# A change to a kernel

A Trainium2 kernel in Tile for eight cores. Each change is traced through the code before it is run; then its result is given, and at the end why.

## The inputs

From the reference program:

~~~python
D_MODEL = 1024
BATCH = 1
SEQ = 512
DEPTH = 2
GRID_W = 64
CTX_LEN = 256
Q_BLOCK = 128
ROPE_BASE = 10000.0
EPS = 1e-6
A_HEADS = 4
A_HD = 64
A_VD = 2 * A_HD
B_HEADS = 8
B_NOPE = 64
B_ROPE = 32
B_QK = B_NOPE + B_ROPE
B_VD = 64
B_QLORA = 384
B_KVLORA = 256
POOL_WINDOWS = (2, 4, 8, 16)
POOL_GROUP = 128
C_WIDTH = len(POOL_WINDOWS) * POOL_GROUP
D_WIDTH = 512
N_BRANCH = 4
BRANCH_W = 512
D_FF = 4 * D_MODEL
IN_SIZES = (2 * A_HEADS * A_HD, 2 * A_HEADS * A_HD, A_HEADS * A_VD,
            B_QLORA, B_KVLORA, B_ROPE,
            C_WIDTH,
            D_WIDTH, D_WIDTH, D_WIDTH,
            N_BRANCH * D_MODEL)
D_IN = sum(IN_SIZES)
kernel_name = 'hybrid_parallel_gated_diffusion_block'
_drawn_inputs = setup_float32
def setup_float32(seed: int = 0) -> dict:
    key = jax.random.key(0)
    ks = jax.random.split(key, 26)
    f32 = jnp.float32
    def nrm(k, shape, scale):
        return jax.random.normal(k, shape, f32) * scale
    def gain(k, shape, noise=0.05):
        return 1.0 + nrm(k, shape, noise)
    return {
        'x': nrm(ks[0], (BATCH, SEQ, D_MODEL), 1.0),
        'c': nrm(ks[1], (BATCH, D_MODEL), 1.0),
        'ctx': nrm(ks[2], (BATCH, CTX_LEN, D_MODEL), 1.0),
        'c_ctx': nrm(ks[3], (D_MODEL,), 1.0),
        'w_mod': nrm(ks[4], (DEPTH, D_MODEL, 6 * D_MODEL), D_MODEL ** -0.5),
        'b_mod': nrm(ks[5], (DEPTH, 6 * D_MODEL), 0.02),
        'g_norm1': gain(ks[6], (DEPTH, D_MODEL)),
        'g_norm2': gain(ks[7], (DEPTH, D_MODEL)),
        'w_in': nrm(ks[8], (DEPTH, D_MODEL, D_IN), D_MODEL ** -0.5),
        'gq_a': gain(ks[9], (DEPTH, A_HD)),
        'gk_a': gain(ks[10], (DEPTH, A_HD)),
        'lam_a': nrm(ks[11], (DEPTH, 4, A_HD), 0.1),
        'g_sub_a': gain(ks[12], (DEPTH, A_VD)),
        'g_cq': gain(ks[13], (DEPTH, B_QLORA)),
        'w_uq': nrm(ks[14], (DEPTH, B_QLORA, B_HEADS * B_QK), B_QLORA ** -0.5),
        'g_ckv': gain(ks[15], (DEPTH, B_KVLORA)),
        'w_ukv': nrm(ks[16], (DEPTH, B_KVLORA, B_HEADS * (B_NOPE + B_VD)), B_KVLORA ** -0.5),
        'gq_b': gain(ks[17], (DEPTH, B_QK)),
        'gk_b': gain(ks[18], (DEPTH, B_QK)),
        'w_pool': nrm(ks[19], (DEPTH, len(POOL_WINDOWS), POOL_GROUP, POOL_GROUP), POOL_GROUP ** -0.5),
        's_pool': gain(ks[20], (DEPTH, C_WIDTH), 0.1),
        'w_conv': nrm(ks[21], (DEPTH, 3, D_WIDTH), 3 ** -0.5),
        'w_branch': nrm(ks[22], (DEPTH, N_BRANCH, BRANCH_W, D_MODEL), BRANCH_W ** -0.5),
        'w_o': nrm(ks[23], (DEPTH, D_MODEL, D_MODEL), D_MODEL ** -0.5),
        'w_ff1': nrm(ks[24], (DEPTH, D_MODEL, D_FF), D_MODEL ** -0.5),
        'w_ff2': nrm(ks[25], (DEPTH, D_FF, D_MODEL), D_FF ** -0.5),
    }
def setup_float32(seed=0):
    import zlib
    import numpy as np
    out = dict(_drawn_inputs(seed))
    spreads = {}
    factors = {'gq_a': 8.0,
     'gk_a': 8.0,
     'lam_a': 3.855,
     'g_sub_a': 4.611,
     'g_cq': 8.0,
     'g_ckv': 8.0,
     'gq_b': 8.0,
     'gk_b': 8.0}
    for name, (base, spread) in spreads.items():
        noise = np.random.default_rng([zlib.crc32(name.encode()), seed]).standard_normal(out[name].shape)
        drawn = base * np.exp(spread * noise) if base else spread * noise
        out[name] = jnp.asarray(drawn.astype(out[name].dtype))
    for name, factor in factors.items():
        out[name] = (out[name] * factor).astype(out[name].dtype)
    return out
def setup_inputs():
    return {k: jnp.asarray(v).astype(jnp.bfloat16) for k, v in setup_float32(0).items()}
~~~

## The kernel

This version passes the check below. Parts that the changes do not touch are left out, as marked.

~~~python
import math
import numpy as np
import concourse.bass as bass
from concourse import mybir
from concourse.kernels.custom_comms import mesh
F32 = mybir.dt.float32
F16 = mybir.dt.float16
BF16 = mybir.dt.bfloat16
ACT = mybir.ActivationFunctionType
ALU = mybir.AluOpType
AX = mybir.AxisListType
G8 = [list(range(8))]
# ... lines 13 to 70 left out
def kernel(tc, ins, outs):
    nc = tc.nc
    V, S, P, T = nc.vector, nc.scalar, nc.gpsimd, nc.tensor
# ... lines 74 to 79 left out
    with contextlib.ExitStack() as st:
        st.enter_context(tc.manual_schedule(engines={mybir.EngineType.SP, mybir.EngineType.Pool}))
        cp = st.enter_context(tc.sbuf_pool(name="const", bufs=1))
# ... lines 83 to 85 left out
        sm = st.enter_context(tc.sbuf_pool(name="small", bufs=3))
# ... lines 87 to 90 left out
        def big(which=None):
            if which is None:
                which = order[0][turn[0] % len(order[0])]
                turn[0] += 1
            return pb.tile([128, 1024], F32, tag="p" + which, name="big")
        def tpt():
            return pt.tile([128, 1024], F16, tag="tp", name="tp")
        def tps():
            return pt.tile([128, 512], F32, tag="tp", name="tps")
        def keep_warm(n, tag):
            pw = big(tag)
            for _ in range(n):
                T.matmul(pw[:, 0:512].rearrange("p (a b) -> p a b", a=4), lhsT=ones[:], rhs=ones[:].unsqueeze(1).to_broadcast([128, 4, 128]), start=True, stop=True)
        def kp(a):
            return a.rearrange("(k p) n -> p k n", p=128)
        def load_mod(l, W, eng, dep=None):
            hs = []
            wmd = kp(ins["w_mod"][l])
            for i, tag in enumerate(("e1a", "e1b")):
                wm = ap.tile([128, 4, 768], BF16, tag=tag, name="wmod")
                if dep is not None and i == 0:
                    P.tensor_copy(wm[0:1, 0, 0:1], dep)
                for k in range(0, 4, 2):
                    eng.dma_start(out=wm[:, k:k + 2], in_=wmd[:, 4 * i + k:4 * i + k + 2])
                hs.append(wm)
# ... lines 116 to 126 left out
        def load_qkv(l, W, eng, a, b, step=4):
            src = kp(ins["w_in"][l])
            for k in range(0, 8, step):
                eng.dma_start(out=W["qkv"][:, k:k + step, a:b], in_=src[:, k:k + step, a:b])
# ... lines 131 to 143 left out
        def load_u(l, W, eng, dep=None):
            wu = ap.tile([128, 4352], BF16, tag="R8", name="wu")
            if dep is not None:
                P.tensor_copy(wu[0:1, 0:1], dep)
            wuq = wu[:, 0:2304].rearrange("p (k n) -> p k n", k=3)
            wukv = wu[:, 2304:4352].rearrange("p (k n) -> p k n", k=2)
# ... lines 150 to 159 stand in the diff
            for i, off in enumerate((O_PC, O_PX, O_PB) if part == 1 else ()):
                eng.dma_start(out=w2[:, :, 128 + 64 * i:192 + 64 * i], in_=src[:, :, bass.ds(pid * 64 + off, 64)])
            for n in ((2, 3, 0, 1) if part == 2 else ()):
                eng.dma_start(out=w2[:, :, 320 + 128 * n:448 + 128 * n], in_=src[:, :, bass.ds(pid * 128 + (O_G + 1024 * n), 128)])
        def load_p2_small(l, W):
            wpl = ap.tile([128, 64], BF16, tag="wpool", name="wpool")
            nc.sync.dma_start(out=wpl[:], in_=ins["w_pool"][l, 0])
            W["pool"] = wpl
            spl = ap.tile([64, 1], BF16, tag="spool", name="spool")
            nc.sync.dma_start(out=spl[:], in_=ins["s_pool"][l, bass.ds(pid * 64, 64)].unsqueeze(1), allow_slow_non_contiguous=True)
            W["spool"] = spl
            wcv = ap.tile([128, 3], BF16, tag="wconv", name="wconv")
            nc.sync.dma_start(out=wcv[64:128, :], in_=ins["w_conv"][l].rearrange("a c -> c a"), allow_slow_non_contiguous=True)
            W["conv"] = wcv
        def load_br(l, W, eng):
            wbr = ins["w_branch"][l]
            wbA = ap.tile([128, 4, 128], BF16, tag="wbA", name="wbA")
            eng.dma_start(out=wbA[:], in_=wbr[0].rearrange("(k p) d -> p k d", p=128))
            wbB = ap.tile([128, 4, 128], BF16, tag="wbB", name="wbB")
            eng.dma_start(out=wbB[:], in_=wbr[1].rearrange("(k p) d -> p k d", p=128))
            wbC = ap.tile([128, 8, 128], BF16, tag="wbC", name="wbC")
            eng.dma_start(out=wbC[0:64], in_=wbr[2].rearrange("(k p) d -> p k d", p=64))
            eng.dma_start(out=wbC[64:128], in_=wbr[3].rearrange("(k p) d -> p k d", p=64))
            W["bA"], W["bB"], W["bC"] = wbA, wbB, wbC
        def load_wo(l, W, eng):
            wo = ap.tile([128, 8, 1024], BF16, tag="R16", name="wo")
            for k in range(0, 8, 2):
                eng.dma_start(out=wo[:, k:k + 2], in_=kp(ins["w_o"][l])[:, k:k + 2])
            W["o"] = wo
        def load_f1(l, W, eng):
            w1 = ap.tile([128, 8, 512], BF16, tag="R13", name="wf1")
            for k in range(0, 8, 4):
                eng.dma_start(out=w1[:, k:k + 4], in_=kp(ins["w_ff1"][l])[:, k:k + 4])
            W["f1"] = w1
        def load_f2(l, W, eng, dep):
            wf2 = ap.tile([128, 4, 1024], BF16, tag="R8", name="wf2")
            P.tensor_copy(wf2[0:1, 0, 0:1], dep)
            for k in range(0, 4, 2):
                eng.dma_start(out=wf2[:, k:k + 2], in_=kp(ins["w_ff2"][l])[:, k:k + 2])
            W["f2"] = wf2
        W, Wn = {}, {}
        cc = cp.tile([128, 2, 8], BF16, name="cc")
        nc.sync.dma_start(out=cc[:, 0, :], in_=ins["c"][0].rearrange("(k p) -> p k", p=128), allow_slow_non_contiguous=True)
        nc.sync.dma_start(out=cc[:, 1, :], in_=ins["c_ctx"][:].rearrange("(k p) -> p k", p=128), allow_slow_non_contiguous=True)
        x0 = cp.tile([96, 1024], BF16, name="x0")
# ... lines 205 to 208 left out
        ident = cp.tile([128, 128], F16, name="ident")
        nc.sync.dma_start(out=ident[:], in_=id_d[:, :])
        new_qkv(W)
        src0 = kp(ins["w_in"][0])
# ... lines 213 to 218 stand in the diff
        cth = cp.tile([128, 2, 8], F32, name="cth")
        S.activation(cth[:], cc[:], ACT.Exp, scale=-1.0)
        csl = cp.tile([128, 2, 8], F32, name="csl")
        V.tensor_scalar(cth[:], cth[:], 1.0, None, ALU.add)
# ... lines 223 to 227 left out
        def rstd_act(out, src, parts, g, scale, mid=None):
            lnv = sm.tile([128, 32], F32, tag="rs_l", name="rs_l")
            S.activation(lnv[0:parts, 0:g], src, ACT.Ln, scale=scale, bias=eps[0:parts])
            S.activation(out, lnv[0:parts, 0:g], ACT.Exp, scale=-0.5)
        def mods_own(W):
# ... lines 233 to 237 left out
            mown = sm.tile([128, 6, 2], F32, tag="mown", name="mown")
            msum = sm.tile([128, 6, 2], F32, tag="msum", name="msum")
            pvv = ps[:, 0:24].rearrange("p (i b h) -> p i b h", i=6, b=2)
            V.tensor_copy(mown[:], pvv[:, :, :, 0])
            V.tensor_tensor(msum[:], mown[:], pvv[:, :, :, 1], ALU.add)
            V.tensor_tensor(mown[:], msum[:], W["bmod"][:].unsqueeze(2).to_broadcast([128, 6, 2]), ALU.add)
            return mown
        def mods_gather(l, W, mown):
# ... lines 246 to 249 left out
            for z, i in ((0, 1), (1, 4)):
                tmp = sm.tile([128, 8, 2], F32, tag="ab_t", name="ab_t")
                V.tensor_scalar(tmp[:], mv[:, i], 1.0, None, ALU.add)
                V.tensor_tensor(AB[:, z], tmp[:], W["gn"][:, z, :].unsqueeze(2).to_broadcast([128, 8, 2]), ALU.mult)
            return mv, AB
        def gt_rep(mv, z):
            i = (2, 5)[z]
            rep = t1_.tile([128, 8, 96], F16, tag="xn", name="mrep")
            sc = (0.5, 1.0)[z]
            P.tensor_scalar(rep[:, :, 0:64], mv[:, i, :, 0:1].to_broadcast([128, 8, 64]), sc, None, ALU.mult)
            P.tensor_scalar(rep[:, :, 64:96], mv[:, i, :, 1:2].to_broadcast([128, 8, 32]), sc, None, ALU.mult)
            return rep
        def gt_mm(rep, z, gt, tag):
            pg = big(tag)
            for k in range(8):
                T.matmul(pg[0:96, k * 128:(k + 1) * 128], lhsT=rep[:, k, :], rhs=ident[:], start=True, stop=True)
            S.copy(gt[:, z, 0:512], pg[0:96, 0:512])
            V.tensor_copy(gt[:, z, 512:1024], pg[0:96, 512:1024])
        def row_rstd(xh, nt):
            scr = t1_.tile([96, 1024], F16, tag="xn", name="sqscr")
            ss = sm.tile([128, 3], F32, tag="ss1", name="ss1")
# ... lines 271 to 310 left out
        def gate_load(dst, dep):
            P.tensor_copy(dst, dep)
        gate_load(W["qkv"][0:1, 4, 1536:1537], mods[0][1][0:1, 0, 0, 0:1])
        nc.sync.dma_start(out=W["qkv"][:, 4:8, 1536:2208], in_=src0[:, 4:8, 1536:2208])
        load_qkv(0, W, nc.sync, 0, 1024, 2)
        rope = cp.tile([96, 192], F32, name="rope")
# ... lines 317 to 319 left out
        for l in range(2):
# ... lines 321 to 323 left out
            NT = 768 if L0 else 512
# ... lines 325 to 330 left out
            hg = ap.tile([128, 8, 8 * nt], F16, tag="R16", name="hg")
            hLo = hx = None
            if L0:
# ... lines 334 to 339 left out
                ph = big("C")
# ... lines 341 to 344 left out
                for k0 in (0, 4):
                    ks = slice(k0, k0 + 4)
                    t = tp_.tile([128, 4, 96], F32, tag="h0_t", name="h0_t")
                    for a, b, c in ((0, 64, 0), (64, 96, 1)):
                        n = b - a
                        V.tensor_tensor(t[:, :, a:b], pv[:, ks, a:b], AB[:, 0, ks, c:c + 1].to_broadcast([128, 4, n]), ALU.mult)
                        V.tensor_tensor(t[:, :, a:b], t[:, :, a:b], mv[:, 0, ks, c:c + 1].to_broadcast([128, 4, n]), ALU.add)
                    S.copy(hT[:, ks, :], t[:])
                    (P if k0 == 0 else V).tensor_tensor(hLo[:, ks, :], t[:], hT[:, ks, :], ALU.subtract)
                mesh.tile_mesh_allgather_device(tc, hg[:], hT[:].rearrange("p k c -> p (k c)"), "R p f -> S p R f", replica_groups=G8)
                load_p2(0, W, nc.sync, 0)
                load_qkv(0, W, nc.sync, 1024, 1536, 4)
                load_u(0, W, nc.sync)
                load_p2(0, W, nc.sync, 1)
                load_p2(0, W, nc.sync, 2)
                load_p2_small(0, W)
                load_br(0, W, nc.sync)
                band = ap.tile([128, 5, 128], F16, tag="band", name="band")
                nc.sync.dma_start(out=band[:], in_=band_d[bass.ds(pid, 1)].rearrange("a p j t -> (a p) j t"))
            else:
# ... lines 365 to 378 stand in the diff
            P.tensor_tensor(S2[:, :, 32:64], rope[:, 96:128].unsqueeze(1).to_broadcast([96, 2, 32]), gb2[:, :, 0:32], ALU.mult)
            CB = ap.tile([96, 2, 32], F32, tag="CB", name="CB")
            SB = ap.tile([96, 2, 32], F32, tag="SB", name="SB")
            for z, o in ((0, 192), (1, 288)):
                P.tensor_tensor(CB[:, z], rope[:, 128:160], gb[:, o:o + 32], ALU.mult)
                P.tensor_tensor(SB[:, z, 0:16], rope[:, 160:176], gb[:, o + 16:o + 32], ALU.mult)
                P.tensor_tensor(SB[:, z, 16:32], rope[:, 176:192], gb[:, o:o + 16], ALU.mult)
            gnp = ap.tile([96, 64], F32, tag="gnp", name="gnp")
            P.tensor_tensor(gnp[:], gb[:, 128:192], gb[:, 224:288], ALU.mult)
            lp = ap.tile([128, 2, 64], F32, tag="lamp", name="lamp")
            ltv = W["lam"][:].rearrange("p (a b) -> p a b", a=4)
            P.tensor_tensor(lp[:], ltv[:, 0:4:2, :], ltv[:, 1:4:2, :], ALU.mult)
            ls = sm.tile([128, 2], F32, tag="lams", name="lams")
            V.reduce_sum(ls[:], lp[:], AX.X)
            le = sm.tile([128, 2], F32, tag="lame", name="lame")
            S.activation(le[:], ls[:], ACT.Exp)
            nlam = sm.tile([128, 1], F32, tag="nlam", name="nlam")
            V.tensor_tensor(nlam[:], le[:, 1:2], le[:, 0:1], ALU.subtract)
# ... lines 397 to 402 stand in the diff
                n = b - a
                for k in range(8):
                    T.matmul(ps[0:96, 0:n], lhsT=hT[:, k, :], rhs=wq[:, k, a:b], start=(k == 0), stop=(k == 7 and not lo))
# ... lines 406 to 408 left out
            def colproj(ps, c0, c1, po=0, ks=range(8)):
                m = c1 - c0
                for k in ks:
                    T.matmul(ps[po:po + m, 0:512], lhsT=w2[:, k, c0:c1], rhs=hgv[:, :, k, 0:64], start=(k == 0), stop=(k == 7))
                    if L0:
                        T.matmul(ps[po:po + m, 512:768], lhsT=w2[:, k, c0:c1], rhs=hgv[:, :, k, 64:96], start=(k == 0), stop=(k == 7))
# ... lines 415 to 418 left out
                QA, KA, EA = 0, 32, 128
                QB, KB, EB = 0, 64, 256
            exsA = ap.tile([128, 8, EA], F16, tag="e1a", name="exsA")
# ... lines 422 to 429 stand in the diff
                own_proj(p1[:, 512:1024], O_CKV, O_CKV + 288, L0)
                p2 = big("B")
                own_proj(p2[:, 0:512], O_KA, O_KA + 512, L0)
                own_proj(p2[:, 512:1024], O_QA, O_QA + 512, L0)
                sqt = ap.tile([96, 1024], F32, tag="t6", name="sqt")
                ss3 = sm.tile([96, 3], F32, tag="ss3", name="ss3")
                for j, (a, b) in enumerate(((0, 384), (512, 768), (768, 800))):
                    S.activation(sqt[:, a:b], p1[0:96, a:b], ACT.Square, scale=(b - a) ** -0.5, accum_out=ss3[:, j:j + 1])
                rs3 = sm.tile([96, 3], F32, tag="rs3", name="rs3")
                rstd_act(rs3[:], ss3[:], 96, 3, 1.0)
                lat16 = ap.tile([96, nhl, 640], F16, tag="mprod", name="lat16")
                if L0:
                    latn = ap.tile([96, 640], F32, tag="qBg", name="latn")
                    for (a, b, o, j) in ((0, 384, 0, 0), (512, 768, 384, 1)):
                        V.scalar_tensor_tensor(latn[:, o:o + b - a], p1[0:96, a:b], rs3[:, j:j + 1], gb[:, 320 + o:320 + o + b - a], ALU.mult, ALU.mult)
                        S.copy(lat16[:, 0, o:o + b - a], latn[:, o:o + b - a])
# ... lines 446 to 450 left out
                kr = sm.tile([96, 3, 32], F32, tag="kr", name="kr")
# ... lines 452 to 454 left out
                krt = sm.tile([96, 2, 32], F16, tag="krt", name="krt")
                P.tensor_tensor(kr[:, 2], kr[:, 0], kr[:, 1], ALU.add)
                P.tensor_copy(krt[:, 0], kr[:, 2])
                if L0:
                    P.tensor_tensor(krt[:, 1], kr[:, 2], krt[:, 0], ALU.subtract)
                for z in range(nhl):
                    P.tensor_copy(kB[:, :, z, 64:96], krt[:, z:z + 1, :].to_broadcast([96, 8, 32]))
                uc = ap.tile([128, 774], F32, tag="uc", name="uc")
                P.memset(uc[64:128, :], 0.0)
# ... lines 464 to 467 left out
                        j = z * 5 + i
                        T.transpose(tl[:, j * 96:(j + 1) * 96], lat16[:, z, i * 128:(i + 1) * 128], ident96)
                S.copy(latT[:], tl[:, 0:5 * nhl * 96].rearrange("p (j c) -> p j c", c=96))
# ... lines 471 to 480 stand in the diff
                V.tensor_tensor(v1, p2v, C2[:].unsqueeze(2).to_broadcast([96, 2, 8, 64]), ALU.mult)
                V.tensor_tensor(v2[:, :, :, 0:32], p2v[:, :, :, 32:64], S2[:, :, 0:32].unsqueeze(2).to_broadcast([96, 2, 8, 32]), ALU.mult)
                V.tensor_tensor(v2[:, :, :, 32:64], p2v[:, :, :, 0:32], S2[:, :, 32:64].unsqueeze(2).to_broadcast([96, 2, 8, 32]), ALU.mult)
# ... lines 484 to 486 left out
                pq = big("A")
# ... lines 488 to 492 left out
                S.copy(vsv[:, :, 0, 0:128], pv3)
                P.tensor_copy(vsv[:, :, 1, 0:128], vsv[:, :, 0, 0:128])
                pk = big("B")
# ... lines 496 to 501 left out
                pu = big("C")
                colproj(pu, 0, 128)
                rsb = rsA16[:].unsqueeze(2).to_broadcast([96, 16, 64])
                w1_ = tt1.rearrange("p (g d) -> p g d", d=64)
                w2_ = tt2.rearrange("p (g d) -> p g d", d=64)
                V.tensor_tensor(tt1, tt1, tt2, ALU.add)
                kqA = ap.tile([96, 2048 if L0 else 1024], F16, tag="x1", name="kqA")
                if L0:
# ... lines 510 to 513 left out
                    S.copy(kA[:, :, 0], kv_)
                    S.copy(qA[:, :, 0], w2_[:, 8:16])
# ... lines 516 to 521 left out
                ssB = sm.tile([96, 24], F32, tag="ssB", name="ssB")
# ... lines 523 to 529 left out
                u16 = ap.tile([128, NT], F16, tag="yB", name="u16")
                S.copy(u16[:], pu[:, 0:NT])
                S.copy(vsv[:, :, 0, 128:256], pk[0:96, 512:1024].rearrange("p (h d) -> p h d", d=128))
                P.tensor_copy(vsv[:, :, 1, 128:256], vsv[:, :, 0, 128:256])
                rsB = sm.tile([96, 24], F32, tag="rsB", name="rsB")
                lnB = sm.tile([96, 24], F32, tag="lnB", name="lnB")
                def rstdB():
                    S.activation(lnB[:, 0:16], ssB[:, 0:16], ACT.Ln, scale=1.0 / 64, bias=eps[0:96])
                    S.activation(lnB[:, 16:24], ssB[:, 16:24], ACT.Ln, scale=1.0 / 32, bias=eps[0:96])
                    S.activation(rsB[:], lnB[:], ACT.Exp, scale=-0.5)
# ... lines 540 to 542 left out
                for hp in range(2):
# ... lines 544 to 553 left out
                    for hh in range(2):
# ... lines 555 to 558 left out
                        else:
                            S.copy(dst, sr)
# ... lines 561 to 563 left out
                if L0:
# ... lines 565 to 567 left out
                    for m in range(2):
                        qd = exsA[:, :, QA + 48 * m:QA + 48 * m + 48].rearrange("p (h s) c -> p h s c", s=2)
                        S.copy(qd[:, :, :, 0:32], tqv[:, :, m, 0:64].rearrange("p h (s c) -> p h s c", s=2))
                        S.copy(qd[:, :, :, 32:48], tqv[:, :, m, 64:96].rearrange("p h (s c) -> p h s c", s=2))
# ... lines 572 to 578 left out
                vd = ap.tile([128, 6, 256], F16, tag="vd", name="vd")
                mesh.tile_mesh_alltoall_device(tc, vd[:], vs[:], "R (t p) S f -> S (R p) t f", sizes={"p": 16, "t": 6}, replica_groups=G8)
                pc_ = big("C")
                colproj(pc_, 128, 256)
# ... lines 583 to 588 stand in the diff
                r1 = tt2[:, 0:256].rearrange("p (h d) -> p h d", d=32)
                r2 = tt2[:, 256:512].rearrange("p (h d) -> p h d", d=32)
                for half in range(2):
# ... lines 592 to 595 left out
                    if L0:
                        S.copy(qB[:, hs, 0, 0:64], b1[:, hs])
# ... lines 598 to 601 left out
                S.copy(pcs[64:128, 0:NT], pc_[0:64, 0:NT])
# ... lines 603 to 605 left out
                pbp = big("A")
                colproj(pbp, 256, 320, 64)
                segs = [(0, 512, 1)] + ([(512, 768, 515)] if L0 else [])
                if L0:
                    V.tensor_tensor(b2, b2, gnb, ALU.mult)
                    S.copy(kB[:, :, 0, 0:64], b2)
                    V.tensor_tensor(r1, r1, r2, ALU.add)
                    V.tensor_tensor(r2, r1, rrb, ALU.mult)
                    V.tensor_tensor(kB[:, :, 1, 0:64], b2, kB[:, :, 0, 0:64], ALU.subtract)
                    S.copy(qB[:, :, 0, 64:96], r2)
                else:
                    V.tensor_tensor(kB[:, :, 0, 0:64], b2, gnb, ALU.mult)
                    V.tensor_tensor(r1, r1, r2, ALU.add)
                    V.tensor_tensor(qB[:, :, 0, 64:96], r1, rrb, ALU.mult)
                for a, b, o in segs:
                    V.tensor_tensor(uc[64:128, o:o + b - a], pcs[64:128, a:b], pc_[64:128, a:b], ALU.mult)
# ... lines 622 to 625 left out
                S.copy(d16[:], pd[:, 0:ntile * 64].rearrange("p (t c) -> p t c", c=64))
                S.preload_act_table_set("exp_and_others")
                qb = 48 if L0 else 32
                for hp in range(2):
# ... lines 630 to 635 left out
                    cpy = V.tensor_copy if hp else S.copy
                    cpy(dst[:, :, 0], src)
                    cpy(dst[:, :, 1], src)
                th = ap.tile([128, 4, NT], F16, tag="t6", name="th")
                def gate(n, tag, ks=range(8)):
                    pg = big(tag)
                    colproj(pg, 320 + 128 * n, 448 + 128 * n, 0, ks)
                    rest = range(ks[-1] + 1, 8)
                    return (lambda: colproj(pg, 320 + 128 * n, 448 + 128 * n, 0, rest)) if len(rest) else None, lambda: S.activation(th[:, n, :], pg[:, 0:NT], ACT.Tanh, scale=0.5)
                g2b, g2 = gate(2, "C", range(4))
                for hp in range(2):
# ... lines 647 to 651 left out
                    for s_ in range(2):
                        cpy = V.tensor_copy if hp else S.copy
# ... lines 654 to 656 left out
                exB = ap.tile([96, 8, EB], F16, tag="e2b", name="exB")
# ... lines 658 to 660 left out
                py = big("B")
# ... lines 662 to 671 left out
                _, g3 = gate(3, "C")
                ycp = ap.tile([128, NT], F16, tag="ycp", name="ycp")
                spf = sm.tile([64, 1], F32, tag="spf", name="spf")
                V.tensor_copy(spf[:], W["spool"][:])
                S.activation(ycp[0:64, :], py[0:64, 0:NT], ACT.Copy, scale=spf[:])
                g3()
                wcf = sm.tile([128, 3], F32, tag="wcf", name="wcf")
                V.tensor_copy(wcf[64:128], W["conv"][64:128])
                cacc = ap.tile([128, 768], F32, tag="mprod", name="cacc")
                cac2 = ap.tile([128, 768], F32, tag="macc", name="cac2")
                for a, b, o in segs:
                    n = b - a
                    V.tensor_scalar(cacc[64:128, a:b], uc[64:128, o:o + n], wcf[64:128, 1:2], None, ALU.mult)
                    V.scalar_tensor_tensor(cac2[64:128, a:b], uc[64:128, o - 1:o - 1 + n], wcf[64:128, 0:1], cacc[64:128, a:b], ALU.mult, ALU.add)
                    V.scalar_tensor_tensor(cacc[64:128, a:b], uc[64:128, o + 1:o + 1 + n], wcf[64:128, 2:3], cac2[64:128, a:b], ALU.mult, ALU.add)
                V.tensor_tensor(ycp[64:128, :], cacc[64:128, 0:NT], pbp[64:128, 0:NT], ALU.mult)
                nA = 384 if L0 else 256
                yg = ap.tile([128, 8 * (NT + 2 * nA)], F16, tag="R34", name="yg")
# ... lines 690 to 696 stand in the diff
                qBg = ap.tile([96, 2, nhl, nA], F16, tag="qBg", name="qBg")
                qAg = ap.tile([128, nhl, nA], F16, tag="qAg", name="qAg")
                for m in range(nhl):
                    cpy = P.tensor_copy if m else V.tensor_copy
# ... lines 701 to 703 left out
                for hh in range(2):
                    cpy = P.tensor_copy if hh else V.tensor_copy
# ... lines 706 to 713 left out
                def merge(n, first, last, tag):
                    box = {}
                    mms = []
                    for a, b, ta, tb_ in msx:
                        if n < 2:
                            ygn, wbn = (ygA, W["bA"]) if n == 0 else (ygB, W["bB"])
                            for h in range(4):
                                if a == 0:
                                    rhs = ygn[:, 2 * h:2 * h + 2, 0:256].rearrange("p s (r i) -> p r s i", i=32)
                                else:
                                    rhs = ygn[:, 2 * h:2 * h + 2, 256:384].rearrange("p s (r i) -> p r s i", i=16)
                                mms.append((a, b, wbn[:, h, :], rhs, h == 0, h == 3))
                        else:
                            rows = slice(0, 64) if n == 2 else slice(64, 128)
                            for r in range(8):
                                mms.append((a, b, W["bC"][rows, r, :], ygc[rows, r, a:b], r == 0, r == 7))
                    def mm(part):
                        if "pp" not in box:
                            box["pp"] = big(tag)
                        for a, b, w, rhs, st_, sp_ in part:
                            T.matmul(box["pp"][:, a:b], lhsT=w, rhs=rhs, start=st_, stop=sp_)
                    def tail():
                        pp = box["pp"]
                        if first:
# ... lines 738 to 744 stand in the diff
                        for a, b, ta, tb_ in msx:
                            w = tb_ - ta
                            V.tensor_tensor(ms[:, :, ta:tb_], macc[:, a:b].rearrange("p (r i) -> p r i", i=w), mprod[:, a:b].rearrange("p (r i) -> p r i", i=w), ALU.add)
                    tail.is_tail = True
                    return [(lambda part=mms[i:i + 4]: mm(part)) for i in range(0, len(mms), 4)] + [tail]
                def max_exp(ps, nk, scale, pout):
                    mx = sm.tile([128, 1], F32, tag="mx", name="mx")
                    V.reduce_max(mx[:], ps[:, 0:nk], AX.X)
                    nb = sm.tile([128, 1], F32, tag="nb", name="nb")
                    V.tensor_scalar(nb[:], mx[:], -scale, None, ALU.mult)
                    sden = sm.tile([128, 1], F32, tag="sden", name="sden")
                    S.activation(pout[:, 0:nk], ps[:, 0:nk], ACT.Exp, scale=scale, bias=nb[:], accum_out=sden[:])
                    return sden
                def diag(sden, second):
                    rd = sm.tile([128, 1], F32, tag="rd", name="rd")
# ... lines 760 to 766 left out
                def ptrans(pairs, nkt, dsts):
                    step = 3 if nkt == 6 else 2
                    for g, t0 in enumerate(range(0, nkt, step)):
# ... lines 770 to 774 left out
                        if g == 0:
                            S.copy(dsts(t0, step), src)
# ... lines 777 to 779 left out
                def scoreA(co, a, m):
                    ps = big()
                    qs = slice(256, 384) if co else slice(a * 128, a * 128 + 128)
                    for c0, c1, ka, kb in SEG[co]:
                        if L0:
                            for z in range(2):
                                kz = KA + (m * 2 + z) * 96
                                T.matmul(ps[:, c0:c1], lhsT=qAg[:, m, qs], rhs=exA[:, :, kz + ka:kz + kb].rearrange("p r (t i) -> p t r i", i=16), start=(z == 0), stop=(z == 1))
                        else:
                            rows = slice(m * 64, m * 64 + 64)
                            T.matmul(ps[:, c0:c1], lhsT=qAg[rows, 0, qs],
                                     rhs=exA[rows, :, KA + ka:KA + kb].rearrange("p r (t i) -> p t r i", i=16), start=True, stop=True)
                    nk = 256 if co else 768
                    pe = tp_.tile([128, 768], F16, tag="peA%d" % m, name="peA")
                    return lambda: (pe, max_exp(ps, nk, 0.125, pe))
                def scoreB(co, a, hh):
                    ps = big()
                    qs = slice(256, 384) if co else slice(a * 128, a * 128 + 128)
                    pairs = ((0, 0), (0, 1), (1, 0)) if L0 else ((0, 0),)
                    for c0, c1, ka, kb in SEG[co]:
                        for i, (zq, zk) in enumerate(pairs):
                            kz = KB + (hh * nhl + zk) * 96
                            T.matmul(ps[:, c0:c1], lhsT=qBg[:, hh, zq, qs], rhs=exB[:, :, kz + ka:kz + kb].rearrange("p r (t i) -> p t r i", i=16), start=(i == 0), stop=(i == len(pairs) - 1))
# ... lines 803 to 818 left out
                def endA1():
# ... lines 820 to 824 left out
                    S.copy(yAu[:, 0:nA], po[:, 0:nA])
                    eA["po"] = yAu
                    eA["sq"] = sqA
                def endA2():
                    po = tps()
                    T.matmul(po[:, 0:nA], lhsT=ones[:], rhs=eA["sq"][:, 0:nA], start=True, stop=True)
                    rA = ap.tile([128, 2, 384], F32, tag="uc", name="rA")
                    S.activation(rA[:, 0, 0:nA], po[:, 0:nA], ACT.Ln, scale=1.0 / 128, bias=eps[:])
                    S.activation(rA[:, 1, 0:nA], rA[:, 0, 0:nA], ACT.Exp, scale=-0.5)
# ... lines 834 to 837 left out
                def endB(hh):
# ... lines 839 to 841 left out
                    S.copy(yB[rows, :], po[rows, 0:nA])
# ... lines 843 to 849 left out
                tiles = [("A", co, a, m) for co, a in cos for m in range(2)] + [("B", co, a, hh) for hh in range(2) for co, a in cos]
                n_t = len(tiles)
                gt = ap.tile([96, 2, 1024], F16, tag="gt", name="gt")
                reps = [gt_rep(mv, 0)]
                load_f2(l, W, nc.sync, ygc[0:1, 0, 0:1])
                load_f1(l, W, nc.sync)
                load_wo(l, W, nc.sync)
# ... lines 857 to 863 stand in the diff
                soon = []
                started = [False]
                defer = []
                for i in range(n_t + 2):
# ... lines 868 to 879 stand in the diff
                        defer.pop(0)()
                    if 1 <= i <= n_t:
                        kind, co, a, x = tiles[i - 1]
                        dgs[i - 1] = diag(sc[i - 1][1], x if kind == "A" else 0)
                    if i >= 2:
                        kind, co, a, x = tiles[i - 2]
                        nkt = 2 if co else 6
                        if kind == "A":
                            if x == 1:
                                ptrans([(sc[j][0], dgs[j]) for j in (i - 3, i - 2)], nkt, dA(co, a))
                                if (co, a) == cos[-1]:
                                    soon += [endA1, endA2, endA3, lambda: started.__setitem__(0, True)]
                        else:
                            ptrans([(sc[i - 2][0], dgs[i - 2])], nkt, dB(co, a, x))
                            if (co, a) == cos[-1]:
                                if x == 0:
                                    soon.append(lambda: endB(0))
                                else:
                                    while soon:
                                        soon.pop(0)()
# ... lines 900 to 911 stand in the diff
                    fill.pop(0)()
                while fillA:
                    fillA.pop(0)()
                gt_mm(reps[1], 1, gt, "B")
                for f in merge(1, False, True, "A"):
                    f()
                keep_warm(8, "C")
            mr = ap.tile([128, 8, nt], F16, tag="qBmr", name="mr")
            mesh.tile_mesh_alltoall_device(tc, mr[:], ms[:], "R p S f -> S p R f", replica_groups=G8)
            if L0:
                load_mod(1, Wn, nc.sync, mr[0:1, 0, 0:1])
                load_mod_small(1, Wn)
                new_qkv(Wn)
# ... lines 925 to 928 left out
            for j, (c0, c1) in enumerate(((0, 512), (512, 768), (768, 1024))):
                pw = tps()
                for k in range(8):
# ... lines 932 to 937 stand in the diff
            def send_h2(g):
                mesh.tile_mesh_allgather_device(tc, hg2[:, g], h2[:, 4 * g:4 * g + 4].rearrange("p k c -> p (k c)"), "R p f -> S p R f", replica_groups=G8)
            modulate16(x1, rs, mv, AB, 1, 3, nt, h2, after=send_h2)
            h2v = hg2[:].rearrange("p g r (k c) -> p g r k c", k=4)
# ... lines 942 to 947 stand in the diff
                if g == 0:
                    pfs[m] = big()
                pf = pfs[m]
# ... lines 951 to 956 left out
            for m in range(4):
# ... lines 958 to 962 left out
                S.activation(ar[:, 0:NT], pf[:, 0:NT], ACT.Relu)
# ... lines 964 to 966 left out
                if L0 and m == 0:
                    gate_load(Wn["qkv"][0:1, 0, 1536:1537], hg2[0:1, 1, 0, 0:1])
                    load_qkv(1, Wn, nc.sync, 1536, 2208, 4)
                    load_qkv(1, Wn, nc.sync, 0, 1024, 2)
                    load_qkv(1, Wn, nc.sync, 1024, 1536, 4)
            if L0:
                load_p1_small(1, Wn)
# ... lines 974 to 976 left out
            for ci, (c0, c1, tg) in enumerate(chunks):
                w = c1 - c0
                fp = ap.tile([128, ntile, w], F16, tag=("e1a", "e1b", "qBg")[ci], name="fpt")
                fr = ap.tile([nt, 8, w], F16, tag=("e2a", "e2b", "PTB")[ci], name="frt")
                per = 1024 // w
                for t in range(0, ntile, per):
                    m = min(per, ntile - t)
                    pf = big()
                    for tt in range(m):
                        for k in range(4):
                            T.matmul(pf[:, tt * w:(tt + 1) * w], lhsT=aT[:, k, (t + tt) * 128:(t + tt + 1) * 128], rhs=W["f2"][:, k, c0:c1], start=(k == 0), stop=(k == 3))
                    h = m // 2
                    S.copy(fp[:, t:t + h, :], pf[:, 0:h * w].rearrange("p (t f) -> p t f", t=h))
                    V.tensor_copy(fp[:, t + h:t + m, :], pf[:, h * w:m * w].rearrange("p (t f) -> p t f", t=m - h))
                mesh.tile_mesh_alltoall_device(tc, fr[:], fp[:], "R (S p) t f -> S (t p) R f", sizes={"p": 16, "t": ntile}, replica_groups=G8)
# ... lines 992 to 999 stand in the diff
                pz = tps()
                for r in range(8):
                    T.matmul(pz[0:nt, 0:w], lhsT=ident[0:nt, 0:nt], rhs=frs[ci][:, r, :], start=(r == 0), stop=(r == 7))
                V.tensor_tensor(x2[0:nt, cs], pz[0:nt, 0:w], gt[0:nt, 1, cs], ALU.mult)
                if L0:
                    V.tensor_tensor(x2[0:nt, cs], x2[0:nt, cs], x1[0:nt, cs], ALU.add)
                else:
                    ob = ap.tile([64, w], BF16, tag=("uc", "macc", "mprod")[ci], name="ob")
                    V.tensor_tensor(ob[:], x2[0:nt, cs], x1[0:nt, cs], ALU.add)
                    if ci == 0:
                        ogt = ap.tile([64, 8192], BF16, tag="R34", name="ogt")
                    ogs = ogt[:, 8 * c0:8 * c1].rearrange("p (r f) -> p r f", r=8)
                    mesh.tile_mesh_allgather_device(tc, ogs, ob[:], "R p f -> S p R f", replica_groups=G8)
# ... lines 1013 to 1017 stand in the diff
~~~

## The check

Each version is built for the chip and then run in the instruction-level simulator with its race detector on. The run must end, and the outputs must be finite and agree with the reference within bounds. A version can fail by a data race, a semaphore race, a deadlock, NaN or inf, wrong values, a read of memory that it has not written, or a refusal by the build. The simulator fills memory that was never written with NaN and refuses most reads of bytes that still belong to an earlier tile. Tile gives a tile its slot at its first write; tiles of one tag take their slots in the order in which the code first writes them, while other ready work may be reordered; a deadlock over slots is found when the kernel is built.

## Change 1, to the kernel above

~~~diff
--- before.py
+++ after.py
@@ -150,10 +150,12 @@
             eng.dma_start(out=wuq, in_=kp(ins["w_uq"][l]))
             eng.dma_start(out=wukv, in_=kp(ins["w_ukv"][l]))
             W["uq"], W["ukv"] = wuq, wukv
-        def load_p2(l, W, eng, part):
+        def load_p2(l, W, eng, part, dep=None):
             src = kp(ins["w_in"][l])
             if part == 0:
                 W["ph2"] = ap.tile([128, 8, 832], BF16, tag="R13", name="wph2")
+                if dep is not None:
+                    P.tensor_copy(W["ph2"][0:1, 0, 0:1], dep)
                 eng.dma_start(out=W["ph2"][:, :, 0:128], in_=src[:, :, bass.ds(pid // 2 * 128 + O_POOL, 128)])
                 return
             w2 = W["ph2"]
@@ -213,6 +215,8 @@
         nc.sync.dma_start(out=W["qkv"][:, 0:4, 1536:2208], in_=src0[:, 0:4, 1536:2208])
         eps = cp.tile([128, 1], F32, name="eps")
         V.memset(eps[:], EPS)
+        onef = cp.tile([128, 1], F32, name="onef")
+        V.memset(onef[:], 1.0)
         ones = cp.tile([128, 128], BF16, name="ones")
         P.memset(ones[:], 1.0)
         cT = cp.tile([128, 8, 4], F16, name="cT")
@@ -365,14 +369,10 @@
                 rs = row_rstd([xres[:, 0:512], xres[:, 512:768], xres[:, 768:1024]], 96)
                 hx = ap.tile([128, 8, 64], F16, tag="hLo", name="hx")
                 modulate16(xres, rs, mv, AB, 0, 0, 96, hT, hx)
-                load_p2_small(1, W)
                 mesh.tile_mesh_allgather_device(tc, hg[:], hx[:].rearrange("p k c -> p (k c)"), "R p f -> S p R f", replica_groups=G8)
-                gate_load(W["ph2"][0:1, 0, 576:577], hg[0:1, 0, 0:1])
-                load_p2(1, W, nc.sync, 2)
-                load_br(1, W, nc.sync)
             hgv = hg[:].rearrange("p r (k c) -> p r k c", k=8)
-            C2 = ap.tile([96, 2, 64], F32, tag="C2", name="C2")
-            S2 = ap.tile([96, 2, 64], F32, tag="S2", name="S2")
+            C2 = ap.tile([96, 2, 64], F32 if L0 else F16, tag="C2", name="C2")
+            S2 = ap.tile([96, 2, 64], F32 if L0 else F16, tag="S2", name="S2")
             gb2 = gb[:, 0:128].rearrange("p (z d) -> p z d", z=2)
             P.tensor_tensor(C2[:], rope[:, 0:64].unsqueeze(1).to_broadcast([96, 2, 64]), gb2, ALU.mult)
             P.tensor_tensor(S2[:, :, 0:32], rope[:, 64:96].unsqueeze(1).to_broadcast([96, 2, 32]), gb2[:, :, 32:64], ALU.mult)
@@ -397,6 +397,12 @@
             V.tensor_scalar(nlam[:], nlam[:], -lam_init, None, ALU.add)
             gsub = sm.tile([128, 1], F32, tag="gsub", name="gsub")
             V.tensor_scalar(gsub[:], W["gs"][:], 1.0 - lam_init, None, ALU.mult)
+            if not L0:
+                load_p2(1, W, nc.sync, 0, hg[0:1, 0, 0:1])
+                load_p2(1, W, nc.sync, 1)
+                load_p2_small(1, W)
+                load_p2(1, W, nc.sync, 2)
+                load_br(1, W, nc.sync)
             wq = W["qkv"]
             w2 = W["ph2"] if "ph2" in W else None
             def own_proj(ps, a, b, lo):
@@ -422,8 +428,9 @@
             exsB = ap.tile([96, 8, EB], F16, tag="e1b", name="exsB")
             vs = ap.tile([96, 8, 256], F16, tag="vsh2", name="vs")
             vsv = vs[:].rearrange("p (h s) f -> p h s f", s=2)
-            ptmp = ap.tile([96, 2048], F32, tag="e2b", name="ptmp")
-            tt1, tt2 = ptmp[:, 0:1024], ptmp[:, 1024:2048]
+            if L0:
+                ptmp = ap.tile([96, 2048], F32, tag="e2b", name="ptmp")
+                tt1, tt2 = ptmp[:, 0:1024], ptmp[:, 1024:2048]
             with tc.manual_schedule(engines={mybir.EngineType.PE, mybir.EngineType.Activation, mybir.EngineType.DVE}):
                 p1 = big("A")
                 own_proj(p1[:, 0:512], O_CQ, O_CQ + 384, L0)
@@ -471,10 +478,16 @@
                 def sq_a():
                     S.activation(sqt[:], p2[0:96, :], ACT.Square)
                 sq_a()
-                p2v = p2[0:96, :].rearrange("p (z g d) -> p z g d", z=2, d=64)
+                if L0:
+                    p2v = p2[0:96, :].rearrange("p (z g d) -> p z g d", z=2, d=64)
+                else:
+                    h16 = ap.tile([96, 4096], F16, tag="e2b", name="h16")
+                    S.copy(h16[:, 0:1024], p2[0:96, :])
+                    p2v = h16[:, 0:1024].rearrange("p (z g d) -> p z g d", z=2, d=64)
+                    tt1, tt2 = h16[:, 1024:2048], h16[:, 2048:3072]
                 ssA16 = sm.tile([96, 16], F32, tag="ss16", name="ss16")
                 V.reduce_sum(ssA16[:], sqt[:].rearrange("p (g d) -> p g d", d=64), AX.X)
-                rsA16 = sm.tile([96, 16], F32, tag="rs16", name="rs16")
+                rsA16 = sm.tile([96, 16], F32 if L0 else F16, tag="rs16", name="rs16")
                 rstd_act(rsA16[:], ssA16[:], 96, 16, 1.0 / 64)
                 v1 = tt1.rearrange("p (z g d) -> p z g d", z=2, d=64)
                 v2 = tt2.rearrange("p (z g d) -> p z g d", z=2, d=64)
@@ -583,6 +596,9 @@
                 pd = tps()
                 for t in range(ntile):
                     T.matmul(pd[:, t * 64:(t + 1) * 64], lhsT=u16[:, t * 128:(t + 1) * 128], rhs=W["pool"][:], start=True, stop=True)
+                if not L0:
+                    ptmp = ap.tile([96, 2048], F32, tag="e2b", name="ptmp")
+                    tt1, tt2 = ptmp[:, 0:1024], ptmp[:, 1024:2048]
                 qB = ap.tile([96, 8, nhl, 96], F16, tag="qBmr", name="qB")
                 b1 = tt1[:, 0:512].rearrange("p (h d) -> p h d", d=64)
                 b2 = tt1[:, 512:1024].rearrange("p (h d) -> p h d", d=64)
@@ -690,7 +706,6 @@
                 ygc = yg[:, 0:8 * NT].rearrange("p (r f) -> p r f", r=8)
                 ygA = yg[:, 8 * NT:8 * (NT + nA)].rearrange("p (r f) -> p r f", r=8)
                 ygB = yg[:, 8 * (NT + nA):8 * (NT + 2 * nA)].rearrange("p (r f) -> p r f", r=8)
-                gate(0, "B")[1]()
                 turn[0] = 0
                 order[0] = "AB"
                 mesh.tile_mesh_allgather_device(tc, ygc, ycp[:], "R p f -> S p R f", replica_groups=G8)
@@ -738,7 +753,10 @@
                             V.scalar_tensor_tensor(macc[:, 0:NT], th[:, n, :], 1.0, pp[:, 0:NT], ALU.add, ALU.mult)
                             return
                         mprod = ap.tile([128, 768], F16, tag="mprod", name="mprod")
-                        V.scalar_tensor_tensor(mprod[:, 0:NT], th[:, n, :], 1.0, pp[:, 0:NT], ALU.add, ALU.mult)
+                        if n < 2:
+                            V.scalar_tensor_tensor(mprod[:, 0:NT], th[:, n, :], 2.0, pp[:, 0:NT], ALU.mult, ALU.mult)
+                        else:
+                            V.scalar_tensor_tensor(mprod[:, 0:NT], th[:, n, :], 1.0, pp[:, 0:NT], ALU.add, ALU.mult)
                         if not last:
                             V.tensor_tensor(macc[:, 0:NT], macc[:, 0:NT], mprod[:, 0:NT], ALU.add)
                             return
@@ -857,7 +875,30 @@
                 def gt0():
                     gt_mm(reps[0], 0, gt, "C")
                     reps.append(gt_rep(mv, 1))
-                fill = merge(2, True, False, "C") + merge(3, False, False, "C") + [gt0]
+                def late_gate(n):
+                    box = {}
+                    c0, c1 = 320 + 128 * n, 448 + 128 * n
+                    def mm(ks):
+                        if "pg" not in box:
+                            box["pg"] = big("C")
+                        colproj(box["pg"], c0, c1, 0, ks)
+                    def ev_a():
+                        box["e"] = ap.tile([128, 768], F32, tag="e1a", name="eg")
+                        S.activation(box["e"][:, 0:NT], box["pg"][:, 0:NT], ACT.Exp, scale=-1.0)
+                    def ev_b():
+                        S.activation(box["e"][:, 0:NT], box["e"][:, 0:NT], ACT.Ln, bias=onef[:])
+                    def ev_c():
+                        S.activation(th[:, n, :], box["e"][:, 0:NT], ACT.Exp, scale=-1.0)
+                    for f in (ev_a, ev_b, ev_c):
+                        f.is_tail = True
+                    w = 2 if L0 else 4
+                    return [(lambda ks=range(k, k + w): mm(ks)) for k in range(0, 8, w)] + [ev_a], ev_b, ev_c
+                def spread(lst, b, c):
+                    return lst[:1] + [b] + lst[1:2] + [c] + lst[2:]
+                ga, gb_, gc_ = late_gate(0)
+                fill = ga + spread(merge(2, True, False, "C"), gb_, gc_)
+                ga, gb_, gc_ = late_gate(1)
+                fill += ga + spread(merge(3, False, False, "C"), gb_, gc_) + [gt0]
                 fillA = merge(0, False, False, "C")
                 nB = len([t for t in tiles if t[0] == "B"])
                 sc, dgs = {}, {}
@@ -868,12 +909,8 @@
                     if soon:
                         soon.pop(0)()
                     if i == 0:
-                        first_two = [scoreA(tiles[j][1], tiles[j][2], tiles[j][3]) for j in range(2)]
-                        gate(1, "C")[1]()
                         S.preload_act_table_set("natural_log_exp_and_others")
-                    if i < 2:
-                        sc[i] = first_two[i]()
-                    elif i < n_t:
+                    if i < n_t:
                         kind, co, a, x = tiles[i]
                         sc[i] = (scoreA(co, a, x) if kind == "A" else scoreB(co, a, x))()
                     while defer:
@@ -900,12 +937,13 @@
                                     endB(1)
                     if i >= 1 and i < n_t:
                         q = fill if fill else (fillA if started[0] else [])
-                        if q:
-                            f = q.pop(0)
-                            if getattr(f, "is_tail", False):
-                                defer.append(f)
-                            else:
-                                f()
+                        n_mm = len([f for f in q if not getattr(f, "is_tail", False)])
+                        for _ in range(2 if n_mm > n_t - 1 - i else 1):
+                            if q and not getattr(q[0], "is_tail", False):
+                                q.pop(0)()
+                            if q and getattr(q[0], "is_tail", False):
+                                defer.append(q.pop(0))
+                                break
                 while defer:
                     defer.pop(0)()
                 while fill:
@@ -932,6 +970,7 @@
                     T.matmul(pw[0:nt, 0:c1 - c0], lhsT=mr[:, k, :], rhs=W["o"][:, k, c0:c1], start=(k == 0), stop=(k == 7))
                 V.tensor_tensor(x1[0:nt, c0:c1], pw[0:nt, 0:c1 - c0], gt[0:nt, 0, c0:c1], ALU.mult)
                 (V if j else P).tensor_tensor(x1[0:nt, c0:c1], x1[0:nt, c0:c1], xin[0:nt, c0:c1], ALU.add)
+            keep_warm(7, "C")
             rs = row_rstd([x1[0:nt, 0:512], x1[0:nt, 512:768], x1[0:nt, 768:1024]], nt)
             h2 = ap.tile([128, 8, nt], F16, tag="vsh2", name="h2")
             hg2 = ap.tile([128, 2, 8, 4 * nt], F16, tag="R16", name="hg2")
@@ -942,6 +981,7 @@
             if L0:
                 mown = mods_own(Wn)
                 mods[1] = mods_gather(1, Wn, mown)
+            keep_warm(9, "C")
             aT = ap.tile([128, 4, NT], F16, tag="t6", name="aT")
             pfs = {}
             def ff1(m, g):
@@ -992,8 +1032,6 @@
                 frs.append(fr)
             if L0:
                 load_u(1, Wn, nc.sync, frs[2][0:1, 0, 0:1])
-                load_p2(1, Wn, nc.sync, 0)
-                load_p2(1, Wn, nc.sync, 1)
             for ci, (c0, c1, tg) in enumerate(chunks):
                 cs = slice(c0, c1)
                 w = c1 - c0
@@ -1013,5 +1051,6 @@
                     ov = outs[0][0].rearrange("(r p) d -> p r d", p=64)
                     nc.sync.dma_start(out=ov[:, :, cs], in_=ogs)
             if L0:
+                keep_warm(14, "A")
                 xres = x2
                 W = Wn
~~~

### Trace

1. Hunks, in order:
- `load_p2` gains `dep` and a Pool copy into `wph2` (tag R13).
- `onef`, a [128,1] F32 constant.
- The layer 1 branch loses `load_p2_small`, the gate copy, `load_p2` part 2 and `load_br`. `C2`, `S2` become F16 in layer 1.
- After `gsub`, layer 1 issues `load_p2` parts 0, 1, small, 2, then `load_br`.
- `ptmp` (tag e2b) is made there only in layer 0.
- Layer 1 gets `h16` (e2b, [96,4096] F16) holding `p2`. `rsA16` becomes F16.
- Layer 1 makes `ptmp` before `qB`.
- `gate(0, "B")` is removed.
- `tail` uses `2*th*pp` for n < 2.
- `late_gate`, `spread` and new `fill` contents: PSUM tag pC, SBUF tag e1a.
- `first_two` and `gate(1, "C")` are removed.
- The fill loop may run two matmul parts per trip.
- `keep_warm(7, "C")`, `keep_warm(9, "C")`, `keep_warm(14, "A")` are added, and the layer 0 `load_p2` prefetch is removed.

2. Moved weights. Does `w2` exist in time? `load_p2(1, W, nc.sync, 0, hg[0:1, 0, 0:1])` sets `W["ph2"]`, and `w2 = W["ph2"] if "ph2" in W else None` comes later, with W being the old Wn. The first-write order in R13 is wph2(0), wf1(0), wph2(1), wf1(1), as coded. wf1(0) is last read by the layer 0 feed-forward, earlier in the code. `P.tensor_copy(W["ph2"][0:1, 0, 0:1], dep)` is a [1,1] SBUF to SBUF copy from F16 to BF16, so Pool touches no PSUM. The part 0 DMA covers that element, which orders it after the copy. The removed gate copy held part 2 back until `hg` arrived. Part 2 now follows part 0 on SP, an engine in manual order. Columns 0:128, 128:320 and 320:832 are all loaded. `wpool`, `spool`, `wconv` and the branch weights are written before `pd`, `py` and `merge` read them. The order holds.

3. F16 path in layer 1. `h16` takes 4096*2 = 8192 bytes per partition, the same as `ptmp` at 2048*4. `S.copy(h16[:, 0:1024], p2[0:96, :])` writes columns 0:1024. `tt1` is 1024:2048 and `tt2` is 2048:3072. `v1` fills all of tt1, the two `v2` lines fill d 0:32 and 32:64 of tt2, then `V.tensor_tensor(tt1, tt1, tt2, ALU.add)`. No unwritten byte is read here. The group sums stay F32: `sqt` and `ssA16`, so there is no low-precision accumulation. Magnitudes are near 1 for p2 and near 8 for the gains, so F16 neither overflows nor loses more than about 2^-11.

4. Second e2b tile. Can a late reader of `h16` cross the first write of `ptmp`? `w1_` and `w2_` are views of `h16`, and `w1_` is consumed for `kqA` before the rebinding. `b1`, `b2`, `r1`, `r2` are formed after `tt1, tt2 = ptmp[:, 0:1024], ptmp[:, 1024:2048]`. The tag order is h16, ptmp, exB, frt. The lines between `kqA` and the rebinding are partly left out. Nothing printed carries data in tt1 or tt2 across it.

5. Gate arithmetic. The old form was (tanh(x/2)+1)*pp, which equals 2*sigmoid(x)*pp. The new form is `Exp(-x)`, then `Ln` with `bias=onef[:]` giving ln(1+e^-x), then `Exp` with scale -1, giving sigmoid. `tail` multiplies by 2.0 for n < 2, so the 0.5 in `gt_rep` still fits. Gates 2 and 3 keep tanh and the `+1` form: merge(2) enters through `first`, merge(3) through the else. The gate argument is of order 1, so Exp stays finite. `onef` is written by `V.memset` early. Are Ln and Exp in the active table? The loop preloads `natural_log_exp_and_others`, and the Skill's page "ScalarE: Activation LUTs" says that set holds both. Gates 2 and 3 run their tanh before that preload.

6. Fill order on pC. Layer 1: late_gate(0) gives two mm parts, `ev_a`, then spread merge(2): mm0, ev_b, mm1, ev_c, tail. In a trip, after a part runs, a tail at the front is moved to `defer` and the loop breaks. The next trip runs `while defer` before any fill. So `ev_a` is coded before merge(2) takes `big("C")`, and merge(2)'s tail before late_gate(1) takes it.
Layer 0 has four parts of width 2 for the gate. If merge(2) gives four parts, the list is mm0, b, mm1, c, mm2, mm3, tail. Can two parts per trip skip a tail? Trip one checks the front after popping; a tail there ends the loop. It cannot. `gt0` follows merge(3)'s tail, and merge(0) follows `gt0`. After the loop, `while defer` precedes `while fill`, so a leftover keeps its order.

7. Tag e1a. `eg` is 768*4 = 3072 bytes, within `wmod` at 4*768*2 = 6144. The printed order is exsA, eg(0), eg(1), then wmod(1) or fpt. exsA is drained by its exchange before the score loop. eg(1)'s `ev_a` follows eg(0)'s `ev_c` in fill order on ScalarE. The tags of the tiles in the left-out part of the loop cannot be checked.

8. Does delaying the gates deadlock with SP? `load_f1` (R13) and `load_wo` (R16) are coded before the loop and must wait for `wph2` and `hg`, both now read by `late_gate`. Everything behind them on SP waits too, possibly the exchanges in `endA3` and `endB`. TensorE is in manual order, and `q = fill if fill else (fillA if started[0] else [])` puts every late_gate part before merge(0), the first reader of `ygA`. The late gates need `hg`, `wph2`, pC and the e1a slot. merge(2) and merge(3), between them, need `ygc`, whose exchange is coded before `load_f2`. `load_f2` itself waits on `wu`, read much earlier, and on `ygc`. SP therefore unblocks before TensorE needs it. No cycle.

9. Removed `first_two` and gate(0). Trip 0 now calls `scoreA(co, a, x)()`, with x = m. Scores alternate A, B from `turn[0] = 0`, and `max_exp` evacuates each. `th[:, 0]` and `th[:, 1]` are first read by merge(0) and merge(1), after both `ev_c` calls. `is_tail` is set on function objects, which is legal. `gb_` does not overwrite `gb`.

10. Warm-up matmuls. Each writes 512 F32 columns, one bank, of a fresh `big` tile with `start=True, stop=True`, and nobody reads it. `ones` is initialised early. The C tile is last used by the warm-up after merge(1). The A tile at the end of layer 0 precedes `p1 = big("A")`. Each is released by its own matmuls, so no slot is held.

11. Forecast: no fault follows from the printed lines. The riskiest new access is the late `colproj` reading `wph2` and `hg` after `load_f1` and `load_wo` were queued. It closes on the `q = fill if fill else ...` line, which keeps those reads ahead of anything that waits on SP. The remaining doubt is the left-out tags in the loop (e1a) and the left-out users of tt1 and tt2. A pass is the likelier result.

Verdict before the run: it passes the check (chance of passing: 82 in 100).

### Result

The version passed the check.

## Why change 1 passed

A near version deadlocked:

~~~text
concourse.bass_interp.DeadlockException: Deadlock detected!
Tile rA_1107 (needed by I-1108, InstActivation from kernel.py::850) is waiting for a slot of tag 'uc' of pool 'a' (bufs=1); all of that tag's slots are held by eg_1084.
Tile tps_1134 (needed by I-1135, InstMatmult from kernel.py::791) is waiting for a slot of tag 'tp' of pool 'ptp' (bufs=2); all of that tag's slots are held by tps_1105, tps_1129.
If the tiles on a line above must be live at the same time, raise bufs= for their tag or give some of them another tag.
Core 0, ins I-1109, InstActivation from kernel.py::851 deadlocked waiting for instruction I-1108, InstActivation from kernel.py::850 to complete in instruction I-1109
[cut]
~~~

From that version to this one:

~~~diff
--- before.py
+++ after.py
@@ -884,5 +884,5 @@
                         colproj(box["pg"], c0, c1, 0, ks)
                     def ev_a():
-                        box["e"] = ap.tile([128, 774], F32, tag="uc", name="eg")
+                        box["e"] = ap.tile([128, 768], F32, tag="e1a", name="eg")
                         S.activation(box["e"][:, 0:NT], box["pg"][:, 0:NT], ACT.Exp, scale=-1.0)
                     def ev_b():
~~~

The riskiest new access is the scratch tile of `late_gate`. It stays live from `ev_a` through `ev_b` to the last read in `ev_c`, and `spread` puts merge parts between these, so it spans several trips of the score loop. At the top of each trip `soon.pop(0)()` can issue `endA2`, ahead of `while defer`. `endA2` runs on ScalarE, whose order is manual.

The line that keeps it right is `box["e"] = ap.tile([128, 768], F32, tag="e1a", name="eg")`. The printed tiles of tag `e1a` (`exsA`, `wmod`, `fpt`) are made outside the score loop, so no printed ScalarE instruction between `ev_a` and `ev_c` needs that slot.

The near version used tag `uc`, shared with `rA`. The message says that `rA_1107`, needed by I-1108, waits for the one `uc` slot held by `eg_1084`. I-1108 is likely the Ln of `endA2`, and I-1109 its Exp. The reads of `eg_1084` that would free the slot are likely queued on ScalarE behind I-1108, so the wait closes on itself. The `tp` line likely follows from it: `tps_1105`, probably the `po` that I-1108 reads, cannot be released.

The deciding rule comes from the message (one slot, `bufs=1`) and the code (manual ScalarE order). That deadlock was found at build, so nothing reached a chip.

The trace in hindsight. The forecast was right. Step 7 decided it: "The printed order is exsA, eg(0), eg(1), then wmod(1) or fpt" holds, and 768*4 = 3072 against 4*768*2 = 6144 recounts. It did not say that `endA2` can be issued between `ev_a` and `ev_c`, so it missed why the choice of tag matters.



Steps 4 and 7 rested partly on left-out lines, for the users of `tt1` and `tt2` and the loop's other tags. Step 8 left open which queue carries the exchanges. The pass shows that none of the three makes a fault in the simulator; it does not show which queue carries the exchanges.

To carry over. When a scratch tile is kept live across deferred steps of a software-pipelined loop on an engine in manual order, check that no instruction issued on that engine between its first write and last read needs a new tile of the same single-slot tag.
